# A change to a kernel

A Trainium2 kernel in Tile for eight cores. Each change is traced through the code before it is run; then its result is given, and at the end why.

## The reference

~~~python
import math
import jax, jax.numpy as jnp
from jax import lax
import numpy as np
D_MODEL = 1024
BATCH = 1
SEQ = 256
DEPTH = 2
CHUNK = 64
N_PREV_CHUNKS = 8
BAND = CHUNK * (N_PREV_CHUNKS + 1)
MAX_REL = 128
HEAD_DIM = 64
MIX_WIDTH = D_MODEL
D_SB = MIX_WIDTH // 2
D_CA = MIX_WIDTH - D_SB
H_SB = D_SB // HEAD_DIM
H_CA = D_CA // HEAD_DIM
SB_QBLOCK = 128
D_FF = int(round(8 * D_MODEL / 3 / 256)) * 256
FFN_RESIDUAL = 0.5
ALPHA = (2 * DEPTH) ** 0.25
BETA_INIT = (8 * DEPTH) ** -0.25
LN_EPS = 1e-5
RMS_EPS = 1e-6
kernel_name = "hybrid_stickbreak_chunkattn_macaron_deepnorm"
def layer_norm(x, g, b):
    xf = x.astype(jnp.float32)
    mu = jnp.mean(xf, axis=-1, keepdims=True)
    xc = xf - mu
    var = jnp.mean(xc * xc, axis=-1, keepdims=True)
    y = xc * lax.rsqrt(var + LN_EPS) * g.astype(jnp.float32) + b.astype(jnp.float32)
    return y.astype(x.dtype)
def swiglu(x, w_gate, w_up, w_down):
    return (jax.nn.silu(x @ w_gate) * (x @ w_up)) @ w_down
def head_rmsnorm(o, g):
    of = o.astype(jnp.float32)
    of = of * lax.rsqrt(jnp.mean(of * of, axis=-1, keepdims=True) + RMS_EPS)
    b, s, h, d = o.shape
    return (of.reshape(b, s, h * d) * g.astype(jnp.float32)).astype(o.dtype)
def stick_breaking_attention(q, k, v):
    seq = q.shape[2]
    scale = 1.0 / math.sqrt(q.shape[-1])
    outs = []
    for i in range(seq // SB_QBLOCK):
        q0 = i * SB_QBLOCK
        q1 = q0 + SB_QBLOCK
        qi = q[:, :, q0:q1]
        kp = k[:, :, :q1]
        vp = v[:, :, :q1]
        z = jnp.einsum('bhqd,bhkd->bhqk', qi, kp).astype(jnp.float32) * scale
        t_pos = q0 + jnp.arange(SB_QBLOCK)[:, None]
        s_pos = jnp.arange(q1)[None, :]
        causal = s_pos < t_pos
        log_keep = jnp.where(causal, jax.nn.log_sigmoid(-z), 0.0)
        log_surv = lax.cumsum(log_keep, axis=3, reverse=True) - log_keep
        w = jnp.where(causal, jnp.exp(jax.nn.log_sigmoid(z) + log_surv), 0.0)
        outs.append(jnp.einsum('bhqk,bhkd->bhqd', w.astype(v.dtype), vp))
    return jnp.concatenate(outs, axis=2)
def chunked_rel_attention(q, k, v, rel_bias):
    b, seq, h, d = q.shape
    n_chunks = seq // CHUNK
    pad = N_PREV_CHUNKS * CHUNK
    scale = 1.0 / math.sqrt(d)
    k_pad = jnp.pad(k, ((0, 0), (pad, 0), (0, 0), (0, 0)))
    v_pad = jnp.pad(v, ((0, 0), (pad, 0), (0, 0), (0, 0)))
    qi = jnp.arange(CHUNK)[:, None]
    kj = jnp.arange(BAND)[None, :]
    rel = qi + pad - kj
    bias = rel_bias[:, jnp.clip(rel, -MAX_REL, MAX_REL) + MAX_REL].astype(jnp.float32)
    neg = jnp.finfo(jnp.float32).min
    def one_chunk(c):
        start = c * CHUNK
        qc = lax.dynamic_slice_in_dim(q, start, CHUNK, axis=1)
        kc = lax.dynamic_slice_in_dim(k_pad, start, BAND, axis=1)
        vc = lax.dynamic_slice_in_dim(v_pad, start, BAND, axis=1)
        sc = jnp.einsum('bqhd,bkhd->bhqk', qc, kc).astype(jnp.float32) * scale + bias
        valid = (start - pad + jnp.arange(BAND)) >= 0
        sc = jnp.where(valid[None, None, None, :], sc, neg)
        p = jax.nn.softmax(sc, axis=-1).astype(v.dtype)
        return jnp.einsum('bhqk,bkhd->bqhd', p, vc)
    out = lax.map(one_chunk, jnp.arange(n_chunks))
    return jnp.moveaxis(out, 0, 1).reshape(b, seq, h, d)
def setup_float32(seed: int = 0) -> dict:
    key = jax.random.key(0)
    ks = jax.random.split(key, 32)
    f32 = jnp.float32
    L, D, F = DEPTH, D_MODEL, D_FF
    std_d = D ** -0.5
    std_f = F ** -0.5
    def nrm(k, shape, std):
        return jax.random.normal(k, shape, f32) * std
    def gain(k, shape):
        return 1.0 + 0.02 * jax.random.normal(k, shape, f32)
    x = jax.random.normal(ks[0], (BATCH, SEQ, D), f32)
    w_in = jnp.concatenate([
        nrm(ks[1], (L, D, D_SB), std_d),
        nrm(ks[2], (L, D, D_SB), std_d),
        nrm(ks[3], (L, D, D_SB), std_d * BETA_INIT),
        nrm(ks[4], (L, D, D_CA), std_d),
        nrm(ks[5], (L, D, D_CA), std_d),
        nrm(ks[6], (L, D, D_CA), std_d * BETA_INIT),
    ], axis=-1)
    return {
        "x": x,
        "ffn1_w_gate": nrm(ks[7], (L, D, F), std_d),
        "ffn1_w_up": nrm(ks[8], (L, D, F), std_d),
        "ffn1_w_down": nrm(ks[9], (L, F, D), std_f * BETA_INIT),
        "ln1_g": gain(ks[10], (L, D)),
        "ln1_b": 0.02 * jax.random.normal(ks[11], (L, D), f32),
        "w_in": w_in,
        "rel_bias": 0.1 * jax.random.normal(ks[12], (L, H_CA, 2 * MAX_REL + 1), f32),
        "sb_out_g": gain(ks[13], (L, D_SB)),
        "ca_out_g": gain(ks[14], (L, D_CA)),
        "w_out": nrm(ks[15], (L, MIX_WIDTH, D), MIX_WIDTH ** -0.5 * BETA_INIT),
        "ln2_g": gain(ks[16], (L, D)),
        "ln2_b": 0.02 * jax.random.normal(ks[17], (L, D), f32),
        "ffn2_w_gate": nrm(ks[18], (L, D, F), std_d),
        "ffn2_w_up": nrm(ks[19], (L, D, F), std_d),
        "ffn2_w_down": nrm(ks[20], (L, F, D), std_f * BETA_INIT),
        "ln3_g": gain(ks[21], (L, D)),
        "ln3_b": 0.02 * jax.random.normal(ks[22], (L, D), f32),
    }
def reference_float32(x, ffn1_w_gate, ffn1_w_up, ffn1_w_down, ln1_g, ln1_b, w_in, rel_bias,
              sb_out_g, ca_out_g, w_out, ln2_g, ln2_b, ffn2_w_gate, ffn2_w_up,
              ffn2_w_down, ln3_g, ln3_b):
    b, seq, _ = x.shape
    cuts = [D_SB, 2 * D_SB, 3 * D_SB, 3 * D_SB + D_CA, 3 * D_SB + 2 * D_CA]
    for l in range(DEPTH):
        x = layer_norm(ALPHA * x + FFN_RESIDUAL * swiglu(x, ffn1_w_gate[l], ffn1_w_up[l], ffn1_w_down[l]),
                       ln1_g[l], ln1_b[l])
        h = x @ w_in[l]
        qa, ka, va, qb, kb, vb = jnp.split(h, cuts, axis=-1)
        to_bhsd = lambda t, nh: t.reshape(b, seq, nh, HEAD_DIM).transpose(0, 2, 1, 3)
        oa = stick_breaking_attention(to_bhsd(qa, H_SB), to_bhsd(ka, H_SB), to_bhsd(va, H_SB))
        oa = oa.transpose(0, 2, 1, 3)
        to_bshd = lambda t, nh: t.reshape(b, seq, nh, HEAD_DIM)
        ob = chunked_rel_attention(to_bshd(qb, H_CA), to_bshd(kb, H_CA), to_bshd(vb, H_CA), rel_bias[l])
        mixed = jnp.concatenate([head_rmsnorm(oa, sb_out_g[l]), head_rmsnorm(ob, ca_out_g[l])], axis=-1)
        x = layer_norm(ALPHA * x + mixed @ w_out[l], ln2_g[l], ln2_b[l])
        x = layer_norm(ALPHA * x + FFN_RESIDUAL * swiglu(x, ffn2_w_gate[l], ffn2_w_up[l], ffn2_w_down[l]),
                       ln3_g[l], ln3_b[l])
    return x
_drawn_inputs = setup_float32
def setup_float32(seed=0):
    import zlib
    import numpy as np
    out = dict(_drawn_inputs(seed))
    spreads = {}
    factors = {}
    for name, (base, spread) in spreads.items():
        noise = np.random.default_rng([zlib.crc32(name.encode()), seed]).standard_normal(out[name].shape)
        drawn = base * np.exp(spread * noise) if base else spread * noise
        out[name] = __import__('jax').numpy.asarray(drawn.astype(out[name].dtype))
    for name, factor in factors.items():
        out[name] = (out[name] * factor).astype(out[name].dtype)
    return out
def setup_inputs():
    return {k: jnp.asarray(v).astype(jnp.bfloat16) for k, v in setup_float32(0).items()}
def reference(**inputs):
    out = reference_float32(**{k: v.astype(jnp.float32) for k, v in inputs.items()})
    return jax.tree.map(lambda v: v.astype(jnp.bfloat16), out)
~~~

## The kernel

This version passes the check below. Lines that stand in the diff are not repeated here, as marked.

~~~python
import ml_dtypes
import numpy as np
from concourse import bass, mybir
ALL = ("core_a", "core_b", "hbm")
# ... lines 5 to 11 stand in the diff
        spec[f + "_w_gate"] = (None, None, ALL)
        spec[f + "_w_up"] = (None, None, ALL)
        spec[f + "_w_down"] = (None, ALL, None)
    return spec
def kernel(tc, ins, outs):
    nc = tc.nc
# ... lines 18 to 101 stand in the diff
            t = cp.tile([128, n], bf, name=name)
            nc.gpsimd.memset(t[:], val)
            nc.gpsimd.affine_select(out=t[:], in_=t[:], pattern=pattern, compare_op=op, fill=fill, base=base, channel_multiplier=mult)
            return t
        def full(name, val, dt=bf, n=128):
            t = cp.tile([128, n], dt, name=name)
# ... lines 108 to 145 stand in the diff
                nc.tensor.transpose(tp[:, c, :], xo[:, c * 128:(c + 1) * 128], ident[0:32, 0:32])
# ... lines 147 to 155 stand in the diff
        agi = [[[cp.tile([128, 4, 16], bf, name=f"agi{s}{h}{j}") for j in range(2)] for h in range(2)] for s in range(NX - 1)]
        ago = [[[cp.tile([128, 8, 4, 16], bf, name=f"ago{s}{h}{j}") for j in range(2)] for h in range(2)] for s in range(NX - 1)]
        fin = [cp.tile([16, D], bf, name=f"fin{h}") for h in range(2)]
        fino = [cp.tile([128, D], bf, name=f"fino{h}") for h in range(2)]
# ... lines 160 to 173 stand in the diff
                    rcv[s][h][j][:].rearrange("p r c t -> p r (c t)"), src[s][h][j][:].rearrange("p r c t -> p r (c t)"),
                    remote_sem=sem, rearrange="R p S f -> S p R f")
                cc.wait_inc(sem, inc, acquire=[rcv[s][h][j][:]])
            def ag(s, h, j):
                sem = cc.sems[s * 8 + h * 4 + 2 + j]
                inc = cc.remote_dma_broadcast_einops(
# ... lines 180 to 276 stand in the diff
                for kb in range(nb):
                    nc.tensor.matmul(z[:, kb, :], ntri[:], sp[:, kb, :], start=False, stop=True, skip_group_check=True)
                    if kb < h:
# ... lines 280 to 317 stand in the diff
                for j in range(2):
                    for k, a_ in enumerate(alphas):
                        nc.tensor.matmul(P[:, 4 * j:4 * j + 4, :], a_[:], xown[h][j][:], start=(j == 0 and k == 0), stop=False, skip_group_check=True)
                for j in range(2):
                    for r in range(8):
                        nc.tensor.matmul(P[:, 4 * j:4 * j + 4, :], scale_id[:], rcv[s][h][j][:, r, :, :], start=False, stop=(r == 7), skip_group_check=True)
                yb = wk.tile([128, 8, 2, 16], bf, tag="yb", name="yb")
                nc.scalar.activation(yb[:, :, 1, :], P[:], ACT.Square)
                nc.vector.tensor_copy(yb[:, :, 0, :], P[:])
                yield
                st = ps.tile([128, 2, 16], f32, tag="sm", bufs=2, name="st")
                for c in range(8):
                    nc.tensor.matmul(st[:], mean1[:], yb[:, c, :, :], start=(c == 0), stop=(c == 7))
                m2 = wk.tile([128, 16], f32, tag="m2", name="m2")
# ... lines 332 to 356 stand in the diff
                            nc.tensor.transpose(ft[:, c, :], yo[:, 4 * j + c, :], ident[:])
                        o = fin[h][:, j * 512:(j + 1) * 512]
                        if j:
                            nc.scalar.copy(o, ft[:].rearrange("p c d -> p (c d)"))
                        else:
                            nc.vector.tensor_copy(o, ft[:].rearrange("p c d -> p (c d)"))
# ... lines 363 to 401 stand in the diff
~~~

## The check

Each version is built for the chip and then run in the instruction-level simulator with its race detector on. The run must end, and the outputs must be finite and agree with the reference within bounds. A version can fail by a data race, a semaphore race, a deadlock, NaN or inf, wrong values, a read of memory that it has not written, or a refusal by the build. The simulator fills memory that was never written with NaN and refuses most reads of bytes that still belong to an earlier tile. Tile gives a tile its slot at its first write; tiles of one tag take their slots in the order in which the code first writes them, while other ready work may be reordered; a deadlock over slots is found when the kernel is built.

## Change 1, to the kernel above

~~~diff
--- before.py
+++ after.py
@@ -5,7 +5,6 @@
 L, D, S, F, FF = 2, 1024, 256, 2816, 352
 ALPHA = (2 * L) ** 0.25
 NEG = -30000.0
-WARM = 8
 def input_shard_spec():
     spec = {"rel_bias": (None, ALL, None), "sb_out_g": (None, ALL), "ca_out_g": (None, ALL)}
     for f in ("ffn1", "ffn2"):
@@ -18,84 +17,95 @@
     bf, f32 = mybir.dt.bfloat16, mybir.dt.float32
     ACT, ALU = mybir.ActivationFunctionType, mybir.AluOpType
     AX = mybir.AxisListType
-    pid = nc.sync.partition_id()
-    pida = nc.scalar.partition_id()
+    ET = mybir.EngineType
     with (
+        tc.manual_schedule(engines={ET.PE, ET.Activation, ET.DVE, ET.SP}),
         tc.sbuf_pool(name="const", bufs=1) as cp,
         tc.sbuf_pool(name="work", bufs=2) as wk,
         tc.psum_pool(name="ps", bufs=1) as ps,
         tc.tile_pool(name="dr", bufs=1, space=bass.MemoryType.DRAM) as dr,
     ):
         nc.scalar.preload_act_table_set("natural_log_exp_and_others")
-        xr = cp.tile([128, 2, D], bf, name="xr")
-        nc.sync.dma_start(out=xr[:, 0, :], in_=ins["x"][0, 0:128, :])
-        ffw = {}
+        wm = cp.tile([128, 128], bf, name="wm")
+        nc.vector.memset(wm[:], 0.0)
+        def warm(n):
+            wt = ps.tile([128, 4, 128], f32, tag="gu", bufs=4, name="wt")
+            for _ in range(n):
+                nc.tensor.matmul(wt[:, 0, :], wm[:], wm[:], start=True, stop=True)
         paced = []
         def ld(out, in_, now=False):
             if now:
                 nc.sync.dma_start(out=out, in_=in_)
             else:
                 paced.append((out, in_))
-        def pace(ins, n):
+        def pace(after, n):
             for _ in range(min(n, len(paced))):
                 d = nc.sync.dma_start(out=paced[0][0], in_=paced[0][1])
                 paced.pop(0)
-                if ins is not None:
-                    tc.add_manual_dep(d.ins, ins.ins.name, mybir.DependencyInfo(mybir.DependencyClass.Sync, mybir.DependencyReason.DATA), reason="pace")
+                if after is not None:
+                    tc.add_manual_dep(d.ins, after.ins.name, mybir.DependencyInfo(mybir.DependencyClass.Sync, mybir.DependencyReason.DATA), reason="pace")
+        ffw, atw = {}, {}
         def load_ffn(l, f, now=False):
             g = cp.tile([128, 8, FF], bf, name=f"wg{l}{f}")
             u = cp.tile([128, 8, FF], bf, name=f"wu{l}{f}")
             d = cp.tile([128, 3, D], bf, name=f"wd{l}{f}")
-            gv = ins[f"ffn{f}_w_gate"][l].rearrange("(c p) f -> p c f", p=128)
-            uv = ins[f"ffn{f}_w_up"][l].rearrange("(c p) f -> p c f", p=128)
-            dv = ins[f"ffn{f}_w_down"][l]
-            for w, v in ((g, gv), (u, uv)):
+            for w, n in ((g, "gate"), (u, "up")):
+                v = ins[f"ffn{f}_w_{n}"][l].rearrange("(c p) f -> p c f", p=128)
                 for i in range(0, 8, 4):
                     ld(w[:, i:i + 4, :], v[:, i:i + 4, :], now)
-                if now and w is g:
-                    ld(xr[:, 1, :], ins["x"][0, 128:256, :], now)
+            dv = ins[f"ffn{f}_w_down"][l]
             for k in range(2):
                 ld(d[:, k, :], dv[k * 128:(k + 1) * 128], now)
             ld(d[0:96, 2, :], dv[256:352], now)
             ffw[l, f] = (g, u, d)
-        atw = {}
-        def load_att(l):
+        def load_att(l, now=False):
             wi = cp.tile([128, 8, 6, 64], bf, name=f"wi{l}")
             wv = ins["w_in"][l].rearrange("(c p) (g f) -> p c g f", p=128, g=6)
             for dst, g in enumerate((0, 3, 1, 4, 2, 5)):
-                ld(wi[:, :, dst, :], wv[:, :, g, bass.ds(pid * 64, 64)])
+                ld(wi[:, :, dst, :], wv[:, :, g, bass.ds(pid * 64, 64)], now)
             wo = cp.tile([128, D], bf, name=f"wo{l}")
-            ld(wo[0:64, :], ins["w_out"][l, bass.ds(pid * 64, 64), :])
-            ld(wo[64:128, :], ins["w_out"][l, bass.ds(pid * 64 + 512, 64), :])
+            ld(wo[0:64, :], ins["w_out"][l, bass.ds(pid * 64, 64), :], now)
+            ld(wo[64:128, :], ins["w_out"][l, bass.ds(pid * 64 + 512, 64), :], now)
             atw[l] = (wi, wo)
+        xr = cp.tile([128, 2, D], bf, name="xr")
+        nc.sync.dma_start(out=xr[:, 0, :], in_=ins["x"][0, 0:128, :])
         load_ffn(0, 1, True)
+        nc.sync.dma_start(out=xr[:, 1, :], in_=ins["x"][0, 128:256, :])
+        pid = nc.sync.partition_id()
         xo = cp.tile([32, D], bf, name="xo")
         for h in range(2):
-            nc.scalar.dma_start(out=xo[h * 16:(h + 1) * 16, :], in_=ins["x"][0, bass.ds(pida * 16 + h * 128, 16), :])
-        vec = cp.tile([100, 128], bf, name="vec")
+            nc.sync.dma_start(out=xo[h * 16:(h + 1) * 16, :], in_=ins["x"][0, bass.ds(pid * 16 + h * 128, 16), :])
+        vec1 = cp.tile([34, 128], bf, name="vec1")
+        vec2 = cp.tile([64, 128], bf, name="vec2")
         names = [f"ln{i}_{gb}" for i in (1, 2, 3) for gb in "gb"]
+        sm_loads = []
         for i, n in enumerate(names):
-            nc.scalar.dma_start(out=vec[i * 16:(i + 1) * 16, :], in_=ins[n].rearrange("l (c p) -> (l c) p", p=128))
-        nc.scalar.dma_start(out=vec[96:98, 0:64], in_=ins["sb_out_g"][:, :])
-        nc.scalar.dma_start(out=vec[96:98, 64:128], in_=ins["ca_out_g"][:, :])
+            v, o = (vec1, i * 16) if i < 2 else (vec2, (i - 2) * 16)
+            sm_loads.append((v[o:o + 16, :], ins[n].rearrange("l (c p) -> (l c) p", p=128)))
+        for o, i in sm_loads[0:2] + [(vec1[32:34, 0:64], ins["sb_out_g"][:, :]), (vec1[32:34, 64:128], ins["ca_out_g"][:, :])]:
+            nc.sync.dma_start(out=o, in_=i)
         tb = {}
         for l in range(L):
             rb = ins["rel_bias"]
             scr = dr.tile([1, 256], bf, name=f"scr{l}")
-            nc.scalar.dma_start(out=scr[0:1, 0:128], in_=rb[l, 0:1, 129:257])
             last = rb[l, 0:1, 256:257]
-            nc.scalar.dma_start(out=scr[0:1, 128:256].rearrange("a (b c) -> (a b) c", c=1),
-                              in_=bass.AP(tensor=last.tensor, offset=last.offset, ap=[[0, 128], [1, 1]]))
             t0 = cp.tile([128, 128], bf, name=f"t0{l}")
             t1 = cp.tile([128, 128], bf, name=f"t1{l}")
             r0 = rb[l, 0:1, 1:256]
-            nc.scalar.dma_start(out=t0[:], in_=bass.AP(tensor=r0.tensor, offset=r0.offset, ap=[[1, 128], [1, 128]]))
             s0 = scr[0:1, :]
-            nc.scalar.dma_start(out=t1[:], in_=bass.AP(tensor=s0.tensor, offset=s0.offset, ap=[[1, 128], [1, 128]]))
+            sm_loads += [
+                (scr[0:1, 0:128], rb[l, 0:1, 129:257]),
+                (scr[0:1, 128:256].rearrange("a (b c) -> (a b) c", c=1), bass.AP(tensor=last.tensor, offset=last.offset, ap=[[0, 128], [1, 1]])),
+                (t0[:], bass.AP(tensor=r0.tensor, offset=r0.offset, ap=[[1, 128], [1, 128]])),
+                (t1[:], bass.AP(tensor=s0.tensor, offset=s0.offset, ap=[[1, 128], [1, 128]])),
+            ]
             tb[l] = (t0, t1)
         load_att(0)
+        wo0 = [paced.pop(), paced.pop()]
+        paced += sm_loads[6:10] + wo0 + sm_loads[2:6]
         load_ffn(0, 2)
         load_ffn(1, 1)
+        paced += sm_loads[10:]
         load_att(1)
         load_ffn(1, 2)
         def tri(name, val, fill, pattern, base, mult, op, n=128):
@@ -108,38 +118,39 @@
             nc.gpsimd.memset(t[:], val)
             return t
         ident = tri("ident", 1.0, 0.0, [[-1, 128]], 0, 1, ALU.is_equal)
+        one = full("one", 1.0, f32, 1)
         half = tri("half", 0.5, 0.0, [[-1, 128]], 0, 1, ALU.is_equal)
+        a_hi = float(np.float32(ALPHA).astype(ml_dtypes.bfloat16))
+        alphas = [tri(f"alpha{i}", v, 0.0, [[-1, 128]], 0, 1, ALU.is_equal) for i, v in enumerate((a_hi, ALPHA - a_hi))]
+        mean1 = full("mean1", 1.0 / D)
         flip = tri("flip", 1.0, 0.0, [[1, 128]], -127, 1, ALU.is_equal)
         ntri = tri("ntri", -1.0, 0.0, [[-1, 128]], 0, 1, ALU.is_ge)
         strict = tri("strict", 0.0, NEG, [[1, 128]], 0, -1, ALU.is_gt)
-        a_hi = float(np.float32(ALPHA).astype(ml_dtypes.bfloat16))
-        alphas = [tri(f"alpha{i}", v, 0.0, [[-1, 128]], 0, 1, ALU.is_equal) for i, v in enumerate((a_hi, ALPHA - a_hi))]
         nones = full("nones", -1.0)
-        mean1 = full("mean1", 1.0 / D)
         bd = full("bd", 0.0)
         nc.gpsimd.memset(bd[0:64, 0:64], 1.0 / 64)
         nc.gpsimd.memset(bd[64:128, 64:128], 1.0 / 64)
-        e5 = full("e5", 1e-5, f32, 1)
         e6 = full("e6", 1e-6, f32, 1)
-        one = full("one", 1.0, f32, 1)
         qlo = full("qlo", 1.0)
         nc.gpsimd.memset(qlo[:, 64:128], 0.0)
         khi = full("khi", NEG)
         nc.gpsimd.memset(khi[:, 0:64], 0.0)
         xT = [[cp.tile([128, 8, 4, 16], bf, name=f"xT{h}{j}") for j in range(2)] for h in range(2)]
         def transpose_x(h):
-            for c in range(8):
-                tp = ps.tile([128, 128], bf, tag="gu", bufs=4, name="tp")
-                nc.tensor.transpose(tp[:], xr[:, h, c * 128:(c + 1) * 128], ident[:])
-                o = xT[h][c // 4][:, :, c % 4, :]
-                i = tp[:].rearrange("p (r t) -> p r t", t=16)
-                if c % 2:
+            for j in range(2):
+                tp = ps.tile([128, 4, 128], bf, tag="gu", bufs=4, name="tp")
+                for c in range(4):
+                    nc.tensor.transpose(tp[:, c, :], xr[:, h, (4 * j + c) * 128:(4 * j + c + 1) * 128], ident[:])
+                o = xT[h][j][:].rearrange("p r c t -> p c r t")
+                i = tp[:].rearrange("p c (r t) -> p c r t", t=16)
+                if j:
                     nc.scalar.copy(o, i)
                 else:
                     nc.vector.tensor_copy(o, i)
         x0 = [[cp.tile([128, 4, 16], bf, name=f"x0{h}{j}") for j in range(2)] for h in range(2)]
         xown = [x0[0], x0[1]]
-        vt = cp.tile([128, 98], f32, name="vt")
+        vt1 = cp.tile([128, 34], f32, name="vt1")
+        vt2 = cp.tile([128, 64], f32, name="vt2")
         def transpose_small():
             tp = ps.tile([128, 8, 32], bf, tag="sm", bufs=2, name="tpo")
             for c in range(8):
@@ -147,9 +158,13 @@
             for h in range(2):
                 for j in range(2):
                     nc.vector.tensor_copy(x0[h][j][:], tp[:, 4 * j:4 * j + 4, h * 16:(h + 1) * 16])
-            tp = ps.tile([128, 98], bf, tag="sm", bufs=2, name="tpv")
-            nc.tensor.transpose(tp[:], vec[0:98, :], ident[0:98, 0:98])
-            nc.vector.tensor_copy(vt[:], tp[:])
+            tp = ps.tile([128, 34], bf, tag="sm", bufs=2, name="tpv")
+            nc.tensor.transpose(tp[:], vec1[:], ident[0:34, 0:34])
+            nc.vector.tensor_copy(vt1[:], tp[:])
+        def transpose_vec2():
+            tp = ps.tile([128, 64], bf, tag="sm", bufs=2, name="tpw")
+            nc.tensor.transpose(tp[:], vec2[:], ident[0:64, 0:64])
+            nc.vector.tensor_copy(vt2[:], tp[:])
         NX = 6
         src = [[[cp.tile([128, 8, 4, 16], bf, name=f"src{s}{h}{j}") for j in range(2)] for h in range(2)] for s in range(NX)]
         rcv = [[[cp.tile([128, 8, 4, 16], bf, name=f"rcv{s}{h}{j}") for j in range(2)] for h in range(2)] for s in range(NX)]
@@ -160,14 +175,7 @@
         louts = [t[:] for s in rcv + ago for h in s for t in h] + [t[:] for t in fino]
         Ks = [cp.tile([128, 2, 128], bf, name=f"K{l}") for l in range(L)]
         Vs = [cp.tile([128, 2, 128], bf, name=f"V{l}") for l in range(L)]
-        def evac(acc, j, s, h):
-            o = src[s][h][j][:].rearrange("p s c t -> p c s t")
-            a = acc[:].rearrange("p c (s t) -> p c s t", t=16)
-            if j:
-                nc.vector.tensor_copy(o, a)
-            else:
-                nc.scalar.copy(o, a)
-        with tc.collective(replica_groups=[list(range(8))], shared_outs=louts, sems=8 * NX) as cc, tc.manual_schedule(engines={mybir.EngineType.PE}):
+        with tc.collective(replica_groups=[list(range(8))], shared_outs=louts, sems=8 * NX) as cc:
             def a2a(s, h, j):
                 sem = cc.sems[s * 8 + h * 4 + j]
                 inc = cc.remote_dma_broadcast_einops(
@@ -180,97 +188,112 @@
                     ago[s][h][j][:].rearrange("p r c t -> p r (c t)"), agi[s][h][j][:].rearrange("p c t -> p (c t)"),
                     remote_sem=sem, repeat="R p f -> S p R f")
                 cc.wait_inc(sem, inc, acquire=[ago[s][h][j][:]])
-            def warm(n):
-                wt = ps.tile([128, 128], f32, tag="gu", bufs=4, name="wt")
-                for _ in range(n):
-                    nc.tensor.matmul(wt[:], nones[:], mean1[:], start=True, stop=True)
-            def proj(specs, xs):
-                for j in range(2):
-                    for p, w in specs:
+            def evac(acc, j, s, h):
+                o = src[s][h][j][:].rearrange("p s c t -> p c s t")
+                a = acc[:].rearrange("p c (s t) -> p c s t", t=16)
+                if j:
+                    nc.vector.tensor_copy(o, a)
+                else:
+                    nc.scalar.copy(o, a)
+                a2a(s, h, j)
+            def proj(p, ws, xs):
+                for j in range(2):
+                    for m, w in enumerate(ws):
                         for c in range(4 * j, 4 * j + 4):
-                            mm = nc.tensor.matmul(p, w(c), xs[j][:, :, c % 4, :], start=(c == 0), stop=(c == 7))
+                            mm = nc.tensor.matmul(p(m), w(c), xs[j][:, :, c % 4, :], start=(c == 0 and m == 0), stop=(c == 7), skip_group_check=True)
                 return mm
-            def ffn(s, h, l, f):
+            def ffn(s, h, l, f, step, paced_after):
                 g, u, d = ffw[l, f]
                 xs = xT[h]
-                hT = wk.tile([128, 3, 128], bf, tag="hT", name="hT")
-                sg = []
                 ms = [(0, 128), (128, 128), (256, 96)]
-                def silu(pg, n):
-                    gc = wk.tile([128, 128], f32, tag="gc", bufs=3, name="gc")
-                    nc.vector.tensor_scalar(out=gc[0:n], in0=pg[0:n], scalar1=-40.0, scalar2=None, op0=ALU.max)
-                    e = wk.tile([128, 128], f32, tag="e", bufs=3, name="e")
-                    nc.scalar.activation(e[0:n], gc[0:n], ACT.Exp, scale=-1.0)
-                    nc.scalar.activation(e[0:n], e[0:n], ACT.Ln, bias=one[0:n])
-                    nc.scalar.activation(e[0:n], e[0:n], ACT.Exp, scale=-1.0)
-                    q = wk.tile([128, 128], f32, tag="sg", bufs=3, name="sg")
-                    nc.vector.tensor_tensor(out=q[0:n], in0=gc[0:n], in1=e[0:n], op=ALU.mult)
-                    sg.append(q)
-                pgs = [ps.tile([128, 128], f32, tag="gu", bufs=4, name=f"pg{m}") for m in range(3)]
-                for grp in ((0, 1), (2,)):
-                    mm = proj([(pgs[m][0:ms[m][1], :], lambda c, m=m: g[:, c, ms[m][0]:sum(ms[m])]) for m in grp], xs)
-                    for m in grp:
-                        silu(pgs[m], ms[m][1])
-                    yield mm
-                for m, (o, n) in enumerate(ms):
-                    pu = ps.tile([128, 128], f32, tag="gu", bufs=4, name="pu")
-                    mm = proj([(pu[0:n, :], lambda c: u[:, c, o:o + n])], xs)
-                    nc.vector.tensor_tensor(out=hT[0:n, m, :], in0=sg[m][0:n], in1=pu[0:n], op=ALU.mult)
-                    yield mm
+                hT = [wk.tile([128, 128], bf, tag=f"hT{m}", name=f"hT{m}") for m in range(3)]
+                pg = ps.tile([128, 2, 128], f32, tag="gu", bufs=4, name="pg")
+                gc = wk.tile([128, 2, 128], f32, tag="gc", name="gc")
+                e = wk.tile([128, 2, 128], f32, tag="e", name="e")
+                pg2 = ps.tile([128, 128], f32, tag="gu", bufs=4, name="pg2")
+                gc2 = wk.tile([128, 128], f32, tag="gc2", name="gc2")
+                e2 = wk.tile([128, 128], f32, tag="e2", name="e2")
+                pus = []
+                def up(m):
+                    o, n = ms[m]
+                    pu = ps.tile([128, 128], f32, tag="gu", bufs=4, name=f"pu{m}")
+                    proj(lambda _: pu[0:n, :], [lambda c: u[:, c, o:o + n]], xs)
+                    pus.append(pu)
+                def hmul(m, q):
+                    n = ms[m][1]
+                    nc.vector.tensor_tensor(out=hT[m][0:n], in0=q, in1=pus[m][0:n], op=ALU.mult)
+                mm = proj(lambda m: pg[:, m, :], [lambda c: g[:, c, 0:128], lambda c: g[:, c, 128:256]], xs)
+                paced_after(mm)
+                nc.vector.tensor_scalar(out=gc[:], in0=pg[:], scalar1=-40.0, scalar2=None, op0=ALU.max)
+                nc.scalar.activation(e[:], gc[:], ACT.Exp, scale=-1.0)
+                step()
+                nc.scalar.activation(e[:], e[:], ACT.Ln, bias=one[:])
+                proj(lambda m: pg2[0:96, :], [lambda c: g[:, c, 256:352]], xs)
+                nc.vector.tensor_scalar(out=gc2[0:96], in0=pg2[0:96], scalar1=-40.0, scalar2=None, op0=ALU.max)
+                step()
+                nc.scalar.activation(e[:], e[:], ACT.Exp, scale=-1.0)
+                up(0)
+                nc.scalar.activation(e2[0:96], gc2[0:96], ACT.Exp, scale=-1.0)
+                step()
+                nc.vector.tensor_tensor(out=gc[:], in0=gc[:], in1=e[:], op=ALU.mult)
+                nc.scalar.activation(e2[0:96], e2[0:96], ACT.Ln, bias=one[0:96])
+                nc.scalar.activation(e2[0:96], e2[0:96], ACT.Exp, scale=-1.0)
+                up(1)
+                hmul(0, gc[:, 0, :])
+                step()
+                hmul(1, gc[:, 1, :])
+                up(2)
+                nc.vector.tensor_tensor(out=gc2[0:96], in0=gc2[0:96], in1=e2[0:96], op=ALU.mult)
+                hmul(2, gc2[0:96])
                 accs = [ps.tile([128, 4, 128], f32, tag="acc", bufs=2, name=f"acc{j}") for j in range(2)]
-                for m0 in ((0, 1), (2,)):
+                for m in range(3):
                     for j in range(2):
+                        n = ms[m][1]
                         for c in range(4):
-                            for m in m0:
-                                n = ms[m][1]
-                                cc_ = (4 * j + c) * 128
-                                nc.tensor.matmul(accs[j][:, c, :], d[0:n, m, cc_:cc_ + 128], hT[0:n, m, :],
-                                                 start=(m == 0 and c == 0), stop=(m == 2), skip_group_check=True)
-                        if m0 == (2,):
+                            cc_ = (4 * j + c) * 128
+                            nc.tensor.matmul(accs[j][:, c, :], d[0:n, m, cc_:cc_ + 128], hT[m][0:n],
+                                             start=(m == 0 and c == 0), stop=(m == 2), skip_group_check=True)
+                        if m == 2:
                             evac(accs[j], j, s, h)
-                            late.append((s, h, j))
-                        yield None
-            def att(s, h, l):
+            def att(s, h, l, step, paced_after):
                 wi, wo = atw[l]
                 xs = xT[h]
                 K, V = Ks[l], Vs[l]
                 nb = h + 1
-                pq = ps.tile([128, 128], f32, tag="gu", bufs=4, name="pq")
-                pk = ps.tile([128, 128], f32, tag="gu", bufs=4, name="pk")
+                xc = wk.tile([128, 8, 128], bf, tag="xc", name="xc")
+                for j in range(2):
+                    nc.vector.tensor_copy(xc[:, 4 * j:4 * j + 4, :].rearrange("p c (r t) -> p c r t", t=16), xs[j][:].rearrange("p r c t -> p c r t"))
+                pqk = ps.tile([128, 2, 128], f32, tag="gu", bufs=4, name="pqk")
                 pv = ps.tile([128, 128], f32, tag="gu", bufs=4, name="pv")
-                proj([(pq[:], lambda c: wi[:, c, 0:2, :]), (pk[:], lambda c: wi[:, c, 2:4, :])], xs)
-                xc = wk.tile([128, 8, 128], bf, tag="xc", name="xc")
-                for j in range(2):
-                    nc.vector.tensor_copy(xc[:, 4 * j:4 * j + 4, :].rearrange("p c (r t) -> p c r t", t=16), xs[j][:].rearrange("p r c t -> p c r t"))
+                mm = proj(lambda m: pqk[:, m, :], [lambda c: wi[:, c, 0:2, :], lambda c: wi[:, c, 2:4, :]], xs)
                 Q = wk.tile([128, 128], bf, tag="Q", name="Q")
-                nc.scalar.activation(Q[:], pq[:], ACT.Copy, scale=0.125)
-                nc.vector.tensor_copy(K[:, h, :], pk[:])
-                yield None
+                nc.scalar.activation(Q[:], pqk[:, 0, :], ACT.Copy, scale=0.125)
+                nc.vector.tensor_copy(K[:, h, :], pqk[:, 1, :])
                 for c in range(8):
                     mm = nc.tensor.matmul(pv[:], xc[:, c, :], wi[:, c, 4:6, :], start=(c == 0), stop=(c == 7))
-                nc.vector.tensor_copy(V[:, h, :], pv[:])
-                yield mm
+                paced_after(mm)
                 z = ps.tile([128, 2, 128], f32, tag="gu", bufs=4, name="z")
-                for kb in range(nb):
-                    nc.tensor.matmul(z[:, kb, :], K[0:64, kb, :], Q[0:64, :], start=(kb == 0), stop=(kb < h), skip_group_check=True)
-                nc.tensor.matmul(z[:, h, :], ident[:], strict[:], start=False, stop=True, skip_group_check=True)
+                nc.tensor.matmul(z[:, h, :], ident[:], strict[:], start=True, stop=False, skip_group_check=True)
+                for kb in range(nb):
+                    nc.tensor.matmul(z[:, kb, :], K[0:64, kb, :], Q[0:64, :], start=False, stop=True, skip_group_check=True)
                 sc = ps.tile([128, 2, 128], f32, tag="gu", bufs=4, name="sc")
-                for kb in range(nb):
-                    nc.tensor.matmul(sc[:, kb, :], Q[64:128, :], K[64:128, kb, :], start=(kb == 0), stop=False, skip_group_check=True)
-                    nc.tensor.matmul(sc[:, kb, :], tb[l][h - kb][:], flip[:], start=False, stop=(kb < h), skip_group_check=True)
-                nc.tensor.matmul(sc[:, h, :], qlo[0:1, :], khi[0:1, :], start=False, stop=True, skip_group_check=True)
-                yield None
+                nc.tensor.matmul(sc[:, h, :], qlo[0:1, :], khi[0:1, :], start=True, stop=False, skip_group_check=True)
+                for kb in range(nb):
+                    nc.tensor.matmul(sc[:, kb, :], tb[l][h - kb][:], flip[:], start=False, stop=False, skip_group_check=True)
+                    nc.tensor.matmul(sc[:, kb, :], Q[64:128, :], K[64:128, kb, :], start=False, stop=True, skip_group_check=True)
                 ab = wk.tile([128, 2, 128], f32, tag="ab", name="ab")
                 nc.scalar.activation(ab[:, 0:nb], z[:, 0:nb], ACT.Abs)
+                nc.vector.tensor_copy(V[:, h, :], pv[:])
                 nc.scalar.activation(ab[:, 0:nb], ab[:, 0:nb], ACT.Exp, scale=-1.0)
-                nc.scalar.activation(ab[:, 0:nb], ab[:, 0:nb], ACT.Ln, bias=one[:])
-                sp = wk.tile([128, 2, 128], bf, tag="sp", name="sp")
-                nc.vector.scalar_tensor_tensor(out=sp[:, 0:nb], in0=z[:, 0:nb], scalar=0.0, in1=ab[:, 0:nb], op0=ALU.max, op1=ALU.add)
                 nm = wk.tile([128, 1], f32, tag="nm", name="nm")
                 nc.vector.tensor_reduce(out=nm[:], in_=sc[:, 0:nb], axis=AX.XY, op=ALU.max, negate=True)
+                nc.scalar.activation(ab[:, 0:nb], ab[:, 0:nb], ACT.Ln, bias=one[:])
                 p = wk.tile([128, 2, 128], bf, tag="p", name="p")
                 sm = wk.tile([128, 1], f32, tag="sm", name="sm")
                 nc.scalar.activation(p[:, 0:nb], sc[:, 0:nb], ACT.Exp, bias=nm[:], accum_out=sm[:])
+                step()
+                sp = wk.tile([128, 2, 128], bf, tag="sp", name="sp")
+                nc.vector.scalar_tensor_tensor(out=sp[:, 0:nb], in0=z[:, 0:nb], scalar=0.0, in1=ab[:, 0:nb], op0=ALU.max, op1=ALU.add)
                 nc.vector.reciprocal(out=sm[:], in_=sm[:])
                 dg = wk.tile([128, 128], bf, tag="dg", name="dg")
                 nc.vector.tensor_scalar(out=dg[:], in0=ident[:], scalar1=sm[:], scalar2=None, op0=ALU.mult)
@@ -280,38 +303,41 @@
                         nc.tensor.matmul(z[:, kb, :], nones[:], sp[:, h, :], start=False, stop=True, skip_group_check=True)
                 w = wk.tile([128, 2, 128], bf, tag="w", name="w")
                 nc.scalar.activation(w[:, 0:nb], z[:, 0:nb], ACT.Exp)
+                step()
                 pT = ps.tile([128, 2, 128], f32, tag="gu", bufs=4, name="pT")
                 for kb in range(nb):
                     nc.tensor.matmul(pT[:, kb, :], p[:, kb, :], dg[:], start=True, stop=True)
                 pTs = wk.tile([128, 2, 128], bf, tag="pTs", name="pTs")
                 nc.vector.tensor_copy(pTs[:, 0:nb], pT[:, 0:nb])
-                yield None
-                o = ps.tile([128, 128], f32, tag="sm", bufs=2, name="o")
+                step()
+                warm(6)
+                o_ = ps.tile([128, 4, 128], f32, tag="acc", bufs=2, name="o")
+                o = o_[:, 0, :]
+                for kb in range(nb):
+                    nc.tensor.matmul(o[0:64, :], V[:, kb, 0:64], w[:, kb, :], start=(kb == 0), stop=(kb == h), skip_group_check=True)
                 for kb in range(nb):
                     nc.tensor.matmul(o[64:128, :], V[:, kb, 64:128], pTs[:, kb, :], start=(kb == 0), stop=(kb == h), skip_group_check=True)
-                for kb in range(nb):
-                    nc.tensor.matmul(o[0:64, :], V[:, kb, 0:64], w[:, kb, :], start=(kb == 0), stop=(kb == h), skip_group_check=True)
-                yield None
                 sq = wk.tile([128, 128], bf, tag="sq", name="sq")
-                nc.scalar.activation(sq[:], o[:], ACT.Square)
-                ms = ps.tile([128, 128], f32, tag="sm", bufs=2, name="ms")
-                nc.tensor.matmul(ms[:], bd[:], sq[:], start=True, stop=True)
-                yield None
+                nc.scalar.activation(sq[:], o, ACT.Square)
+                step()
+                ms_ = ps.tile([128, 4, 128], f32, tag="acc", bufs=2, name="ms")
+                ms = ms_[:, 0, :]
+                nc.tensor.matmul(ms, bd[:], sq[:], start=True, stop=True)
+                warm(8)
                 rs = wk.tile([128, 128], f32, tag="rs", name="rs")
-                nc.scalar.activation(rs[:], ms[:], ACT.Ln, bias=e6[:])
+                nc.scalar.activation(rs[:], ms, ACT.Ln, bias=e6[:])
                 nc.scalar.activation(rs[:], rs[:], ACT.Exp, scale=-0.5)
                 mx = wk.tile([128, 128], bf, tag="mx", name="mx")
-                nc.vector.scalar_tensor_tensor(out=mx[:], in0=o[:], scalar=vt[:, 96 + l:97 + l], in1=rs[:], op0=ALU.mult, op1=ALU.mult)
+                nc.vector.scalar_tensor_tensor(out=mx[:], in0=o, scalar=vt1[:, 32 + l:33 + l], in1=rs[:], op0=ALU.mult, op1=ALU.mult)
                 for j in range(2):
                     acc = ps.tile([128, 4, 128], f32, tag="acc", bufs=2, name=f"acc{j}")
                     for c in range(4):
                         cc_ = (4 * j + c) * 128
                         nc.tensor.matmul(acc[:, c, :], wo[:, cc_:cc_ + 128], mx[:], start=True, stop=True, skip_group_check=True)
                     evac(acc, j, s, h)
-                    late.append((s, h, j))
-                    yield None
+                warm(8)
             def ln(s, h, l, i, scale_id):
-                gcol = (i - 1) * 32 + l * 8
+                vt, gcol = (vt1, l * 8) if i == 1 else (vt2, (i - 2) * 32 + l * 8)
                 gv = vt[:, gcol:gcol + 8].unsqueeze(2).to_broadcast([128, 8, 16])
                 bv = vt[:, gcol + 16:gcol + 24].unsqueeze(2).to_broadcast([128, 8, 16])
                 P = ps.tile([128, 8, 16], f32, tag="sm", bufs=2, name="P")
@@ -332,25 +358,29 @@
                 nc.scalar.activation(m2[:], st[:, 0, :], ACT.Square)
                 mu = wk.tile([128, 16], f32, tag="mu", name="mu")
                 nc.vector.tensor_copy(mu[:], st[:, 0, :])
+                yield
                 nc.vector.scalar_tensor_tensor(out=m2[:], in0=st[:, 1, :], scalar=1e-5, in1=m2[:], op0=ALU.add, op1=ALU.subtract)
                 nc.scalar.activation(m2[:], m2[:], ACT.Ln)
                 nc.scalar.activation(m2[:], m2[:], ACT.Exp, scale=-0.5)
                 y = wk.tile([128, 8, 16], f32, tag="y", name="y")
                 nc.vector.tensor_tensor(out=y[:], in0=P[:], in1=mu[:].unsqueeze(1).to_broadcast([128, 8, 16]), op=ALU.subtract)
                 nc.vector.tensor_tensor(out=y[:], in0=y[:], in1=gv, op=ALU.mult)
+                yield
+                last = s == NX - 1
+                yo = wk.tile([128, 8, 16], bf, tag="yo", name="yo") if last else None
                 rb_ = m2[:].unsqueeze(1).to_broadcast([128, 4, 16])
-                if s < NX - 1:
-                    for j in range(2):
-                        yj = y[:, 4 * j:4 * j + 4, :]
-                        nc.vector.tensor_tensor(out=yj, in0=yj, in1=rb_, op=ALU.mult)
-                        nc.vector.tensor_tensor(out=agi[s][h][j][:], in0=yj, in1=bv[:, 4 * j:4 * j + 4, :], op=ALU.add)
+                yj = [y[:, 4 * j:4 * j + 4, :] for j in range(2)]
+                for j in range(2):
+                    nc.vector.tensor_tensor(out=yj[j], in0=yj[j], in1=rb_, op=ALU.mult)
+                for j in range(2):
+                    o = yo[:, 4 * j:4 * j + 4, :] if last else agi[s][h][j][:]
+                    nc.vector.tensor_tensor(out=o, in0=yj[j], in1=bv[:, 4 * j:4 * j + 4, :], op=ALU.add)
+                    if not last:
                         ag(s, h, j)
+                if not last:
                     xown[h] = agi[s][h]
                     xT[h] = ago[s][h]
                 else:
-                    yo = wk.tile([128, 8, 16], bf, tag="yo", name="yo")
-                    nc.vector.tensor_tensor(out=y[:], in0=y[:], in1=m2[:].unsqueeze(1).to_broadcast([128, 8, 16]), op=ALU.mult)
-                    nc.vector.tensor_tensor(out=yo[:], in0=y[:], in1=bv, op=ALU.add)
                     for j in range(2):
                         ft = ps.tile([16, 4, 128], bf, tag="gu", bufs=4, name="ft")
                         for c in range(4):
@@ -363,39 +393,33 @@
                     sem = cc.sems[s * 8 + h * 4 + 2]
                     inc = cc.remote_dma_broadcast_einops(fino[h][:], fin[h][:], remote_sem=sem, repeat="R t f -> S (R t) f")
                     cc.wait_inc(sem, inc, acquire=[fino[h][:]])
-                    nc.sync.dma_start(out=outs[0][0, h * 128:(h + 1) * 128, :], in_=fino[h][:])
-            late = []
-            quota = {0: 8, 1: 2, 2: 3, 3: 3, 4: 3, 5: 4, 6: 4, 7: 4, 8: 3, 9: 4}
+                    stores.append((outs[0][0, h * 128:(h + 1) * 128, :], fino[h][:]))
+            stores = []
+            quota = {0: 3, 1: 8, 2: 8, 3: 5, 4: 5, 5: 5, 6: 5, 7: 5, 8: 4, 9: 4}
             wins = [(l * 3 + i, h, l, i + 1) for l in range(L) for i in range(3) for h in range(2) if l * 3 + i < NX]
             prev = None
+            warm(24)
             transpose_x(0)
             for s, h, l, stage in wins:
                 k = 2 * s + h
                 if k == 1:
                     transpose_x(1)
                     transpose_small()
+                if k == 3:
+                    transpose_vec2()
+                def step():
+                    if prev is not None:
+                        next(prev, None)
+                def paced_after(mm):
+                    pace(mm, quota.get(k, 0))
                 if stage == 2:
-                    main, at = att(s, h, l), (2, 2)
+                    att(s, h, l, step, paced_after)
                 else:
-                    main, at = ffn(s, h, l, 1 if stage == 1 else 2), (2, 3)
-                for i, mm in enumerate(main):
-                    if mm is not None and quota.get(k, 0):
-                        n = quota[k] if stage == 2 or s == 0 else 1
-                        quota[k] -= n
-                        pace(mm, n)
-                    if prev is not None:
-                        for a in at:
-                            if a == i:
-                                with tc.high_priority():
-                                    next(prev, None)
-                if prev is not None:
-                    with tc.high_priority():
-                        for _ in prev:
-                            pass
-                warm(WARM)
-                while late:
-                    a2a(*late.pop(0))
+                    ffn(s, h, l, 1 if stage == 1 else 2, step, paced_after)
+                step()
                 prev = ln(s, h, l, stage, ident if stage == 2 else half)
             for _ in prev:
                 pass
             pace(None, len(paced))
+            for o, i in stores:
+                nc.sync.dma_start(out=o, in_=i)
~~~

### Trace

1. Hunks in order.
 - Hunk 1 removes `WARM`.
 - Hunk 2 puts PE, Activation, DVE and SP under `tc.manual_schedule`. It adds `wm` and `warm`, moves the small loads to SP, splits `vec` into `vec1` and `vec2`, and reorders `paced`.
 - Hunk 3 reorders constants, drops `e5`, packs `transpose_x` into `[128,4,128]` tiles and adds `vt1`/`vt2`.
 - Hunk 4 splits the small transposes.
 - Hunk 5 drops the inner `manual_schedule`.
 - Hunk 6 makes `evac` call `a2a`, rewrites `proj` and `ffn` with two regions per bank (`pg`, `pqk`), reorders the starts of `z` and `sc`, and replaces yields by `step()`.
 - Hunk 7 moves `o` and `ms` to tag `acc`, adds warm matmuls and uses `vt1`/`vt2`.
 - Hunk 8 adds two yields in `ln` and reshapes its tail.
 - Hunk 9 sets new quotas, a new driver loop and deferred stores.

2. New names. `warm` multiplies `wm` by itself, and `nc.vector.memset(wm[:], 0.0)` precedes it. `WARM`, `e5`, `vec`, `vt`, `late` and `pida` have no remaining printed use. `pid` is set before the `xo` loads and before `load_att(0)`, its first users.

3. Do the paced loads still precede their readers? The list holds:
 - indices 0-5: `wi0`
 - 6-9: `scr0` twice, `t00`, `t10`
 - 10-11: the two halves of `wo0` that were popped off the end
 - 12-15: `vec2`
 - 16-22: ffn(0,2)
 - 23-29: ffn(1,1)
 - 30-33: the layer 1 bias loads
 - 34-41: att(1)
 - 42-48: ffn(1,2)

 Quotas sum to 3, 11, 19, 24, 29, 34, 39, 44, 48, then 49 (all). Window 2 begins with 11 issued, so `wi0`, `t00` and `t10` are there. The second half of `wo0` comes in that window's `paced_after(mm)`, which the code runs after the `pv` matmuls and before `wo[:, cc_:cc_ + 128]`. `vec2` is issued in the same call, ahead of `transpose_vec2()` at k == 3. Window 4 needs index 22 and has 24; window 6 needs 29 and has 34; window 8 needs 41 and has 44; window 10 needs 48 and has 49. Every load is written before its reader.

4. `scr` is read through a hand-made AP built before the writes are traced. Does that lose the order? The instructions themselves are traced at `pace`, both writes ahead of the `t1` read. The AP keeps `s0.tensor`, so the dependency falls on the same tile. The largest offset is 127 + 127 = 254 of 256.

5. Vector columns. `vec1` rows 0-15 are `ln1_g`, 16-31 `ln1_b`, 32-33 the two gains, so all 34 transposed rows are written. `vec2` holds ln2 in rows 0-31 and ln3 in 32-63. For i = 3, l = 1, `gcol` = 40 and `gcol + 24` = 64, the width of `vt2`. `vt1[:, 32 + l:33 + l]` reaches column 33. These agree.

6. Does the `ln` generator finish in time? It now has three yields, so four calls. `ffn` holds four `step()` calls and `att` four, and the driver adds one. So the `ln` of window k-1 ends inside window k, before window k+1 reads `xT[h]`. The first `ln` starts inside window 1, after `transpose_small()`. The `ln` of window 2, which reads `vt2`, starts in window 3 after `transpose_vec2()`. The final `ln` is drained by `for _ in prev`.

7. Written-bits with two regions in a bank. `start=(c == 0 and m == 0)` clears the bank once. The Trainium skill's PSUM page states that `first_mm` clears the bits of the whole 2 KiB bank on the written quadrants, and a later matmul without it overwrites where the bit is clear. With j = 0, m = 1, c = 0 the columns 128-255 are clear, so they are overwritten; c = 1 adds; j = 1 adds to both regions. `pqk` follows the same course. `pg2[0:96]` and `pu` have one region with its own start.

8. `z`: `ident`/`strict` at block h starts and clears the bank. For h = 1, block 0 gets `K·Q` over clear bits and block 1 adds. The later `ntri` and `nones` matmuls add. `sc`: the `qlo`/`khi` product starts, then `tb` and `Q·K` follow for each block. The sums are those of the old order. In `accs` only m = 0, c = 0 starts; c = 1..3 overwrite, and m = 1, 2 add. `o[0:64]` and `o[64:128]` each start in their own quadrants.

9. Could in-order engines deadlock on slots? PSUM holds 4 + 2 + 2 = 8 banks.
 - Tag `gu` in `ffn`: `pg`, `pg2`, `pu0`, `pu1`, then `pu2`. By then `pg` was last read by the `gc` max and `pu0` by `hmul(0)`.
 - In window 11 the two `ft` tiles of `ln` 10 come between `pu1` and `pu2`; they need the slots of `pg` and `pg2`, both read earlier in the code.
 - In `att`: `pqk`, `pv`, `z`, `sc`, then `pT` takes a slot whose reads by `Q` and `K` came earlier. The three `warm` tiles follow `V`'s copy, `w`'s Exp and `p`'s Exp.
 - Tag `acc`: `o` and `ms` take both slots; `acc0` is first written after `mx`, the last reader of `o`, and `rs` has read `ms`.
 - Tag `sm`: only one `ln` is live, with `P` and `st`; the small transposes end their reads at once.

 Each reuse waits on work placed earlier, so no cycle arises.

10. SP order. Paced DMAs wait on a matmul of the same window, and no SP instruction placed earlier waits on a later one. Output stores are last, after the `wait_inc` on `fino`. Which engine runs `wait_inc` is not printed. All eight cores run one program, and each wait follows its own send in that program.

11. Shared banks across engines. `pqk` is read by ACT (`Q`) and DVE (`K`); `z` by ACT and DVE, then written by PE. Each pair lies within a single tile, where Tile serializes engines by bank. In `hmul` only `pus[m]` is in PSUM, and in `mx` only `o`, so the rule of the PSUM page against two PSUM tensor inputs on VectorE is kept.

12. Values. `gc = gc*e` follows e's third activation, and `hmul` comes after it. `gc2`/`e2` run likewise on rows 0:96, and the down matmul reads `hT[2][0:96]`. `sp` reads `ab` after its Ln. `V` is copied before the `o` matmuls. In the `ln` tail both halves are multiplied by `rb_`, then `bv` is added into `agi` or `yo`.

13. SBUF bytes per partition.
 - FFN weights 69632, attention weights 16384, `xr` and `xo` 6144.
 - `vec1`, `vec2`, t tiles and `wm` 1792; constants 3136.
 - `xT`, `x0`, `vt1`, `vt2` 5024.
 - `src` and `rcv` 49152, `agi` and `ago` 23040, `fin` and `fino` 8192, K and V 2048.
 - These make 184544.
 - The work tags sum to 11968, twice 23936.

 The total is 208480 against about 212992 (208 KiB in the SBUF page). It fits by some 4.5 KB.

14. Remote buffers. `src`, `rcv`, `agi` and `ago` are distinct per s, h, j, and the semaphore indices are unchanged. Sending straight from `evac` follows the evacuation copy it reads.

15. Weighing. The riskiest new accesses are the second half of `wo0` and `vec2`, loaded only in window 2. `paced_after(mm)` after the `pv` matmuls closes both. Next is the two-region `proj`, closed by its single start. What remains open is the behaviour of `manual_schedule` around SP and the collective. No printed line leads to a failure, so the forecast is that the version passes.

Verdict before the run: it passes the check (chance of passing: 82 in 100).

### Result

The version passed the check.

## Why change 1 passed

A near version produced NaN or inf:

~~~text
concourse.bass_interp.WorkerFailure: Worker process crashed during simulation: 1 (exit code 1), 2 (exit code 1), 3 (exit code 1), 4 (exit code 1), 5 (exit code 1), 6 (exit code 1), 7 (exit code 1), 8 (exit code 1)
Worker 1 raised bass_rust.NonfiniteError: tpw_638 has 8192 nan elements, 96.96969696969697%
(The other workers' errors are in this exception's `raised`, and on stderr.)
~~~

From that version to this one (the hunks that bear on the fault; 2 others are left out):

~~~diff
--- before.py
+++ after.py
@@ -76,14 +76,13 @@
         for h in range(2):
             nc.sync.dma_start(out=xo[h * 16:(h + 1) * 16, :], in_=ins["x"][0, bass.ds(pid * 16 + h * 128, 16), :])
-        vec1 = cp.tile([32, 128], bf, name="vec1")
-        vec2 = cp.tile([68, 128], bf, name="vec2")
+        vec1 = cp.tile([34, 128], bf, name="vec1")
+        vec2 = cp.tile([64, 128], bf, name="vec2")
         names = [f"ln{i}_{gb}" for i in (1, 2, 3) for gb in "gb"]
+        sm_loads = []
         for i, n in enumerate(names):
             v, o = (vec1, i * 16) if i < 2 else (vec2, (i - 2) * 16)
-            ld(v[o:o + 16, :], ins[n].rearrange("l (c p) -> (l c) p", p=128), i < 2)
-        sm_loads = list(paced)
-        paced.clear()
-        sm_loads.append((vec2[64:66, 0:64], ins["sb_out_g"][:, :]))
-        sm_loads.append((vec2[64:66, 64:128], ins["ca_out_g"][:, :]))
+            sm_loads.append((v[o:o + 16, :], ins[n].rearrange("l (c p) -> (l c) p", p=128)))
+        for o, i in sm_loads[0:2] + [(vec1[32:34, 0:64], ins["sb_out_g"][:, :]), (vec1[32:34, 64:128], ins["ca_out_g"][:, :])]:
+            nc.sync.dma_start(out=o, in_=i)
         tb = {}
         for l in range(L):
@@ -104,7 +103,6 @@
         load_att(0)
         wo0 = [paced.pop(), paced.pop()]
-        paced += sm_loads[4:9] + wo0 + [sm_loads[9]] + sm_loads[0:2]
+        paced += sm_loads[6:10] + wo0 + sm_loads[2:6]
         load_ffn(0, 2)
-        paced += sm_loads[2:4]
         load_ffn(1, 1)
         paced += sm_loads[10:]
@@ -161,10 +159,10 @@
                 for j in range(2):
                     nc.vector.tensor_copy(x0[h][j][:], tp[:, 4 * j:4 * j + 4, h * 16:(h + 1) * 16])
-            tp = ps.tile([128, 32], bf, tag="sm", bufs=2, name="tpv")
-            nc.tensor.transpose(tp[:], vec1[:], ident[0:32, 0:32])
+            tp = ps.tile([128, 34], bf, tag="sm", bufs=2, name="tpv")
+            nc.tensor.transpose(tp[:], vec1[:], ident[0:34, 0:34])
             nc.vector.tensor_copy(vt1[:], tp[:])
         def transpose_vec2():
-            tp = ps.tile([128, 66], bf, tag="sm", bufs=2, name="tpw")
-            nc.tensor.transpose(tp[:], vec2[0:66, :], ident[0:66, 0:66])
+            tp = ps.tile([128, 64], bf, tag="sm", bufs=2, name="tpw")
+            nc.tensor.transpose(tp[:], vec2[:], ident[0:64, 0:64])
             nc.vector.tensor_copy(vt2[:], tp[:])
         NX = 6
@@ -331,5 +329,5 @@
                 nc.scalar.activation(rs[:], rs[:], ACT.Exp, scale=-0.5)
                 mx = wk.tile([128, 128], bf, tag="mx", name="mx")
-                nc.vector.scalar_tensor_tensor(out=mx[:], in0=o, scalar=vt2[:, 64 + l:65 + l], in1=rs[:], op0=ALU.mult, op1=ALU.mult)
+                nc.vector.scalar_tensor_tensor(out=mx[:], in0=o, scalar=vt1[:, 32 + l:33 + l], in1=rs[:], op0=ALU.mult, op1=ALU.mult)
                 for j in range(2):
                     acc = ps.tile([128, 4, 128], f32, tag="acc", bufs=2, name=f"acc{j}")
@@ -408,5 +406,5 @@
                     transpose_x(1)
                     transpose_small()
-                if k == 2:
+                if k == 3:
                     transpose_vec2()
                 def step():
~~~

It holds because every paced load is traced before its first reader, although SP now issues most loads late. The place that the near version got wrong is `vec2`. Its four loads are indices 12 to 15 of `paced`. Quotas 3 and 8 issue 11 entries before window 2, and `paced_after(mm)` in window 2 brings the total to 19. `if k == 3: transpose_vec2()` then reads rows 0-63, all written.

The near version kept the head gains in `vec2` rows 64-65, and `mx` of window 2 read them through `vt2[:, 64 + l:65 + l]`, so it transposed at `k == 2`. Its first 11 entries were the six `wi0` loads, the two gain loads, two `scr` writes and `t0`. The ln2 loads were indices 14-15 and the ln3 loads 23-24. Rows 0-63 were therefore unwritten at the transpose: 64 of 66 columns, 64·128 = 8192 of 8448 elements, the 96.97% that the message gives for `tpw_638`.

Moving the gains to `vec1` lets the transpose wait for window 3. The rule, from Tile's tracking of reads and writes as instructions are traced and from the simulator's NaN fill, is that a read traced before a write does not wait for it. On a chip the near version would likely take stale SBUF bytes (not run).

The trace in hindsight. The forecast was right. Step 3 decided it by counting `paced` against the quotas; step 6 added that the `ln` reading `vt2` starts after `transpose_vec2()` in window 3. Step 2 is wrong in one detail that does not matter: the name `vt` is still used in `ln`, as a local name bound to `vt1` or `vt2`. In steps 3 and 15 the "second half" of `wo0` is the second of the two popped entries, `wo[0:64, :]` at index 11: the pops reverse the order, so `wo[64:128, :]` is index 10 and is issued before window 2. Recounts agree: 49 paced entries, 19 issued through window 2, 184544 + 23936 = 208480 bytes.

Step 10 left open which engine runs `wait_inc`. By default it executes nothing and makes later accesses to the acquired buffers wait, so on SP the output stores, which read `fino` and come last, wait for it. The pass also settles, for the simulator only, step 15's doubt about `manual_schedule` around SP and the collective; the slot order of step 9 was settled when the kernel was built.

To carry over. When loads are issued from a paced list, number the entries and add up the quotas at each first read, counting every row that one transpose takes in. A row needed early should not share a transpose with rows that are loaded later.
